# Expert phase: zero-filling the unused tail of the slot_rows DRAM scratch from the Pool queue

A Trainium2 kernel in raw Bass, reviewed for correctness before it was run.

## The reference

~~~python
import jax, jax.numpy as jnp
from jax import lax
import numpy as np
D_MODEL = 1024
BATCH = 1
SEQ = 1024
DEPTH = 1
DEC_BATCH = 8
DEC_SEQ = 8
PAST_LEN = 1024
PAGE_SIZE = 128
HEAD_DIM = 64
RWKV_HEADS = 4
RWKV_W = RWKV_HEADS * HEAD_DIM
W_LORA = 32
A_LORA = 32
G_LORA = 64
RWKV_PROJ = 3 * RWKV_W + W_LORA + A_LORA + G_LORA
GN_EPS = 64e-5
GMLP_GROUPS = 4
GMLP_W = GMLP_GROUPS * HEAD_DIM
CHUNK = 128
LN_EPS = 1e-5
SB_HEADS = 8
SB_W = SB_HEADS * HEAD_DIM
Q_BLOCK = 128
SB_BIAS_INIT = -6.0
D_MIX = RWKV_W + GMLP_W + SB_W
P_TOTAL = RWKV_PROJ + 2 * GMLP_W + 3 * SB_W
N_GROUPS = 4
EXPERTS_PER_GROUP = 4
N_EXPERTS = N_GROUPS * EXPERTS_PER_GROUP
TOP_K = 2
D_EXPERT = 256
N_MOD = 6
RMS_EPS = 1e-6
kernel_name = "hymba_rwkv7_gmlp_stickbreak_hmoe_step"
def rms_norm(x, g):
    x32 = x.astype(jnp.float32)
    y = x32 * lax.rsqrt(jnp.mean(x32 * x32, axis=-1, keepdims=True) + RMS_EPS)
    return (y * g.astype(jnp.float32)).astype(x.dtype)
def rwkv_step(S, inp):
    r, dec, k, v, a_vec, b_vec = inp
    Sa = jnp.einsum('bhij,bhj->bhi', S, a_vec)
    S = S * dec[:, :, None, :] + Sa[..., None] * b_vec[:, :, None, :] + v[..., None] * k[:, :, None, :]
    y = jnp.einsum('bhij,bhj->bhi', S, r)
    return S, y
def rwkv_mix(p, p_prev, S0, mu, w0, w_up, a0, a_up, g_up, k_k, k_a, r_k, ln_g, ln_b):
    B, T, _ = p.shape
    f32 = jnp.float32
    prev = jnp.concatenate([p_prev[:, None, :].astype(p.dtype), p[:, :-1]], axis=1)
    ps = p + mu * (prev - p)
    o = 3 * RWKV_W
    r = ps[..., 0:RWKV_W]
    k = ps[..., RWKV_W:2 * RWKV_W]
    v = ps[..., 2 * RWKV_W:o]
    wd = ps[..., o:o + W_LORA]
    ad = ps[..., o + W_LORA:o + W_LORA + A_LORA]
    gd = ps[..., o + W_LORA + A_LORA:]
    w = -jax.nn.softplus(-(w0 + jnp.tanh(wd) @ w_up).astype(f32)) - 0.5
    decay = jnp.exp(-jnp.exp(w))
    a = jax.nn.sigmoid((a0 + ad @ a_up).astype(f32))
    g = jax.nn.sigmoid(gd) @ g_up
    def heads(t):
        return t.astype(f32).reshape(B, T, RWKV_HEADS, HEAD_DIM)
    kk = heads(k * k_k)
    kk = kk * lax.rsqrt(jnp.maximum(jnp.sum(kk * kk, axis=-1, keepdims=True), 1e-24))
    ah = heads(a)
    kh = heads(k) * (1.0 + (ah - 1.0) * k_a.reshape(RWKV_HEADS, HEAD_DIM).astype(f32))
    rh, vh, dh = heads(r), heads(v), heads(decay)
    a_vec = -kk
    b_vec = kk * ah
    xs = tuple(jnp.swapaxes(t, 0, 1) for t in (rh, dh, kh, vh, a_vec, b_vec))
    S, y = lax.scan(rwkv_step, S0.astype(f32), xs)
    y = jnp.swapaxes(y, 0, 1)
    mean = jnp.mean(y, axis=-1, keepdims=True)
    var = jnp.mean(jnp.square(y - mean), axis=-1, keepdims=True)
    y = (y - mean) * lax.rsqrt(var + GN_EPS)
    y = y * ln_g.reshape(RWKV_HEADS, HEAD_DIM).astype(f32) + ln_b.reshape(RWKV_HEADS, HEAD_DIM).astype(f32)
    bonus = jnp.sum(rh * kh * r_k.astype(f32), axis=-1, keepdims=True) * vh
    out = ((y + bonus).reshape(B, T, RWKV_W) * g.astype(f32)).astype(p.dtype)
    return out, S.astype(S0.dtype), p[:, -1]
def gmlp_mix(u, v, ln_g, ln_b, ws, bs):
    B, T, _ = u.shape
    f32 = jnp.float32
    u = jax.nn.gelu(u)
    v = jax.nn.gelu(v).astype(f32).reshape(B, T, GMLP_GROUPS, HEAD_DIM)
    mean = jnp.mean(v, axis=-1, keepdims=True)
    var = jnp.mean(jnp.square(v - mean), axis=-1, keepdims=True)
    v = (v - mean) * lax.rsqrt(var + LN_EPS)
    v = v * ln_g.reshape(GMLP_GROUPS, HEAD_DIM).astype(f32) + ln_b.reshape(GMLP_GROUPS, HEAD_DIM).astype(f32)
    n_chunks = -(-T // CHUNK)
    pad = n_chunks * CHUNK - T
    vp = jnp.pad(v, ((0, 0), (0, pad), (0, 0), (0, 0))).reshape(B, n_chunks, CHUNK, GMLP_GROUPS, HEAD_DIM)
    wm = ws.astype(f32) * jnp.tril(jnp.ones((CHUNK, CHUNK), f32))
    mixed = jnp.einsum('gts,bnsgc->bntgc', wm, vp) + jnp.swapaxes(bs.astype(f32), 0, 1)[None, None, :, :, None]
    mixed = mixed.reshape(B, n_chunks * CHUNK, GMLP_W)[:, :T]
    y = (u.astype(f32) * mixed).astype(u.dtype)
    return y, v.reshape(B, T, GMLP_W).astype(u.dtype)
def sb_block(q, k, v, q_pos, k_pos, bias):
    f32 = jnp.float32
    z = jnp.einsum('bqhd,bkhd->bhqk', q.astype(f32), k.astype(f32)) * (HEAD_DIM ** -0.5)
    z = z + bias.astype(f32)[None, :, None, None]
    mask = k_pos[None, :] < q_pos[:, None]
    log_not = jnp.where(mask, jax.nn.log_sigmoid(-z), 0.0)
    shifted = jnp.concatenate([log_not[..., 1:], jnp.zeros_like(log_not[..., :1])], axis=-1)
    tail = lax.cumsum(shifted, axis=3, reverse=True)
    A = jnp.where(mask, jnp.exp(jax.nn.log_sigmoid(z) + tail), 0.0)
    return jnp.einsum('bhqk,bkhd->bqhd', A, v.astype(f32)).astype(q.dtype)
def sb_sweep(q, k_all, v_all, q_offset, bias):
    Tq = q.shape[1]
    outs = []
    for s0 in range(0, Tq, Q_BLOCK):
        s1 = min(s0 + Q_BLOCK, Tq)
        kend = q_offset + s1
        q_pos = q_offset + jnp.arange(s0, s1)
        k_pos = jnp.arange(kend)
        outs.append(sb_block(q[:, s0:s1], k_all[:, :kend], v_all[:, :kend], q_pos, k_pos, bias))
    return jnp.concatenate(outs, axis=1)
def hier_moe(h, rg_w, rg_b, re_w, re_b, wg, wu, wd):
    f32 = jnp.float32
    N = h.shape[0]
    pg = jax.nn.softmax((h @ rg_w + rg_b).astype(f32), axis=-1)
    pg_top, g_idx = lax.top_k(pg, 1)
    el = (h @ re_w + re_b).astype(f32).reshape(N, N_GROUPS, EXPERTS_PER_GROUP)
    el = jnp.take_along_axis(el, g_idx[:, :, None], axis=1)[:, 0]
    pe = jax.nn.softmax(el, axis=-1)
    pe_top, e_idx = lax.top_k(pe, TOP_K)
    pe_top = pe_top / jnp.sum(pe_top, axis=-1, keepdims=True)
    gate = pg_top * pe_top
    ids = g_idx * EXPERTS_PER_GROUP + e_idx
    dense_w = jnp.sum(jax.nn.one_hot(ids, N_EXPERTS, dtype=f32) * gate[..., None], axis=1)
    hid = jax.nn.silu(jnp.einsum('nd,edf->nef', h, wg)) * jnp.einsum('nd,edf->nef', h, wu)
    hid = hid * dense_w[:, :, None].astype(h.dtype)
    return jnp.einsum('nef,efd->nd', hid, wd)
def trunk_layer(x, c, lw, rwkv_S0, rwkv_shift0, past_k, past_v):
    B, T, _ = x.shape
    mod = (jax.nn.silu(c) @ lw['w_mod'] + lw['b_mod']).reshape(B, N_MOD, 1, D_MODEL)
    shift1, scale1, gate1, shift2, scale2, gate2 = (mod[:, i] for i in range(N_MOD))
    h = rms_norm(x, lw['norm1_g']) * (1.0 + scale1) + shift1
    p = h @ lw['w_in']
    o = RWKV_PROJ
    p_rwkv = p[..., :o]
    g_u = p[..., o:o + GMLP_W]
    g_v = p[..., o + GMLP_W:o + 2 * GMLP_W]
    o = o + 2 * GMLP_W
    q = p[..., o:o + SB_W].reshape(B, T, SB_HEADS, HEAD_DIM)
    k = p[..., o + SB_W:o + 2 * SB_W].reshape(B, T, SB_HEADS, HEAD_DIM)
    v = p[..., o + 2 * SB_W:o + 3 * SB_W].reshape(B, T, SB_HEADS, HEAD_DIM)
    y_rwkv, S_new, shift_new = rwkv_mix(p_rwkv, rwkv_shift0, rwkv_S0, lw['rwkv_mu'], lw['rwkv_w0'], lw['rwkv_w_up'],
                                        lw['rwkv_a0'], lw['rwkv_a_up'], lw['rwkv_g_up'], lw['rwkv_k_k'],
                                        lw['rwkv_k_a'], lw['rwkv_r_k'], lw['rwkv_ln_g'], lw['rwkv_ln_b'])
    y_gmlp, v_rows = gmlp_mix(g_u, g_v, lw['gmlp_ln_g'], lw['gmlp_ln_b'], lw['gmlp_ws'], lw['gmlp_bs'])
    if past_k is None:
        k_all, v_all, q_off = k, v, 0
    else:
        k_all = jnp.concatenate([past_k.astype(k.dtype), k], axis=1)
        v_all = jnp.concatenate([past_v.astype(v.dtype), v], axis=1)
        q_off = past_k.shape[1]
    y_sb = sb_sweep(q, k_all, v_all, q_off, lw['sb_bias']).reshape(B, T, SB_W)
    mixed = jnp.concatenate([y_rwkv, y_gmlp, y_sb], axis=-1) @ lw['w_out']
    x = x + gate1 * mixed
    h2 = rms_norm(x, lw['norm2_g']) * (1.0 + scale2) + shift2
    moe = hier_moe(h2.reshape(B * T, D_MODEL), lw['router_g_w'], lw['router_g_b'], lw['router_e_w'],
                   lw['router_e_b'], lw['exp_wg'], lw['exp_wu'], lw['exp_wd']).reshape(B, T, D_MODEL)
    x = x + gate2 * moe
    return x, S_new, shift_new, k, v, v_rows
def setup_inputs(seed: int = 0) -> dict:
    key = jax.random.key(seed)
    ks = iter(jax.random.split(key, 64))
    f32 = jnp.float32
    def nrm(shape, scale=1.0):
        return scale * jax.random.normal(next(ks), shape, f32)
    n_pages = PAST_LEN // PAGE_SIZE
    n_pool = (DEC_BATCH * n_pages * 5) // 4
    x_prompt = nrm((BATCH, SEQ, D_MODEL))
    x_sample = nrm((DEC_BATCH, DEC_SEQ, D_MODEL))
    cache_k = nrm((DEPTH, n_pool, PAGE_SIZE, SB_HEADS, HEAD_DIM))
    cache_v = nrm((DEPTH, n_pool, PAGE_SIZE, SB_HEADS, HEAD_DIM))
    page_table = jax.random.permutation(next(ks), n_pool)[:DEC_BATCH * n_pages].reshape(DEC_BATCH, n_pages).astype(jnp.int32)
    state_rwkv = nrm((DEPTH, DEC_BATCH, RWKV_HEADS, HEAD_DIM, HEAD_DIM), 0.1)
    state_rwkv_shift = nrm((DEPTH, DEC_BATCH, RWKV_PROJ))
    c_prompt = nrm((BATCH, D_MODEL))
    c_sample = nrm((DEC_BATCH, D_MODEL))
    b_mod = nrm((DEPTH, N_MOD, D_MODEL), 0.02).at[:, 2].add(1.0).at[:, 5].add(1.0).reshape(DEPTH, N_MOD * D_MODEL)
    return {
        'x_prompt': x_prompt,
        'x_sample': x_sample,
        'cache_k': cache_k,
        'cache_v': cache_v,
        'page_table': page_table,
        'state_rwkv': state_rwkv,
        'state_rwkv_shift': state_rwkv_shift,
        'c_prompt': c_prompt,
        'c_sample': c_sample,
        'norm1_g': 1.0 + nrm((DEPTH, D_MODEL), 0.02),
        'norm2_g': 1.0 + nrm((DEPTH, D_MODEL), 0.02),
        'w_mod': nrm((DEPTH, D_MODEL, N_MOD * D_MODEL), 0.1 * D_MODEL ** -0.5),
        'b_mod': b_mod,
        'w_in': nrm((DEPTH, D_MODEL, P_TOTAL), D_MODEL ** -0.5),
        'rwkv_mu': jax.random.uniform(next(ks), (DEPTH, RWKV_PROJ), f32),
        'rwkv_w0': jax.random.uniform(next(ks), (DEPTH, RWKV_W), f32, -6.5, -1.5),
        'rwkv_w_up': nrm((DEPTH, W_LORA, RWKV_W), 0.1),
        'rwkv_a0': nrm((DEPTH, RWKV_W), 0.1),
        'rwkv_a_up': nrm((DEPTH, A_LORA, RWKV_W), 0.1),
        'rwkv_g_up': nrm((DEPTH, G_LORA, RWKV_W), G_LORA ** -0.5),
        'rwkv_k_k': 0.85 + nrm((DEPTH, RWKV_W), 0.02),
        'rwkv_k_a': 1.0 + nrm((DEPTH, RWKV_W), 0.02),
        'rwkv_r_k': nrm((DEPTH, RWKV_HEADS, HEAD_DIM), 0.1),
        'rwkv_ln_g': 1.0 + nrm((DEPTH, RWKV_W), 0.02),
        'rwkv_ln_b': nrm((DEPTH, RWKV_W), 0.01),
        'gmlp_ln_g': 1.0 + nrm((DEPTH, GMLP_W), 0.02),
        'gmlp_ln_b': nrm((DEPTH, GMLP_W), 0.01),
        'gmlp_ws': nrm((DEPTH, GMLP_GROUPS, CHUNK, CHUNK), CHUNK ** -0.5),
        'gmlp_bs': 1.0 + nrm((DEPTH, GMLP_GROUPS, CHUNK), 0.02),
        'sb_bias': SB_BIAS_INIT + nrm((DEPTH, SB_HEADS), 0.3),
        'w_out': nrm((DEPTH, D_MIX, D_MODEL), D_MIX ** -0.5),
        'router_g_w': nrm((DEPTH, D_MODEL, N_GROUPS), D_MODEL ** -0.5),
        'router_g_b': nrm((DEPTH, N_GROUPS), 0.01),
        'router_e_w': nrm((DEPTH, D_MODEL, N_EXPERTS), D_MODEL ** -0.5),
        'router_e_b': nrm((DEPTH, N_EXPERTS), 0.01),
        'exp_wg': nrm((DEPTH, N_EXPERTS, D_MODEL, D_EXPERT), D_MODEL ** -0.5),
        'exp_wu': nrm((DEPTH, N_EXPERTS, D_MODEL, D_EXPERT), D_MODEL ** -0.5),
        'exp_wd': nrm((DEPTH, N_EXPERTS, D_EXPERT, D_MODEL), D_EXPERT ** -0.5),
        'final_g': 1.0 + nrm((D_MODEL,), 0.02),
    }
def reference(x_prompt, x_sample, cache_k, cache_v, page_table, state_rwkv, state_rwkv_shift, c_prompt, c_sample,
              norm1_g, norm2_g, w_mod, b_mod, w_in, rwkv_mu, rwkv_w0, rwkv_w_up, rwkv_a0, rwkv_a_up, rwkv_g_up,
              rwkv_k_k, rwkv_k_a, rwkv_r_k, rwkv_ln_g, rwkv_ln_b, gmlp_ln_g, gmlp_ln_b, gmlp_ws, gmlp_bs, sb_bias,
              w_out, router_g_w, router_g_b, router_e_w, router_e_b, exp_wg, exp_wu, exp_wd, final_g):
    B = x_prompt.shape[0]
    DB = x_sample.shape[0]
    n_pages = page_table.shape[1]
    xp, xs = x_prompt, x_sample
    kp_l, vp_l, ks_l, vs_l = [], [], [], []
    Sp_l, shp_l, Ss_l, shs_l, gv_l = [], [], [], [], []
    for l in range(DEPTH):
        lw = dict(norm1_g=norm1_g[l], norm2_g=norm2_g[l], w_mod=w_mod[l], b_mod=b_mod[l], w_in=w_in[l],
                  rwkv_mu=rwkv_mu[l], rwkv_w0=rwkv_w0[l], rwkv_w_up=rwkv_w_up[l], rwkv_a0=rwkv_a0[l],
                  rwkv_a_up=rwkv_a_up[l], rwkv_g_up=rwkv_g_up[l], rwkv_k_k=rwkv_k_k[l], rwkv_k_a=rwkv_k_a[l],
                  rwkv_r_k=rwkv_r_k[l], rwkv_ln_g=rwkv_ln_g[l], rwkv_ln_b=rwkv_ln_b[l], gmlp_ln_g=gmlp_ln_g[l],
                  gmlp_ln_b=gmlp_ln_b[l], gmlp_ws=gmlp_ws[l], gmlp_bs=gmlp_bs[l], sb_bias=sb_bias[l],
                  w_out=w_out[l], router_g_w=router_g_w[l], router_g_b=router_g_b[l], router_e_w=router_e_w[l],
                  router_e_b=router_e_b[l], exp_wg=exp_wg[l], exp_wu=exp_wu[l], exp_wd=exp_wd[l])
        S0 = jnp.zeros((B, RWKV_HEADS, HEAD_DIM, HEAD_DIM), xp.dtype)
        sh0 = jnp.zeros((B, RWKV_PROJ), xp.dtype)
        xp, Sp, shp, kp, vp, _ = trunk_layer(xp, c_prompt, lw, S0, sh0, None, None)
        past_k = cache_k[l][page_table].reshape(DB, n_pages * PAGE_SIZE, SB_HEADS, HEAD_DIM)
        past_v = cache_v[l][page_table].reshape(DB, n_pages * PAGE_SIZE, SB_HEADS, HEAD_DIM)
        xs, Ss, shs, ksm, vsm, gv = trunk_layer(xs, c_sample, lw, state_rwkv[l], state_rwkv_shift[l], past_k, past_v)
        kp_l.append(kp); vp_l.append(vp); ks_l.append(ksm); vs_l.append(vsm)
        Sp_l.append(Sp); shp_l.append(shp); Ss_l.append(Ss); shs_l.append(shs); gv_l.append(gv)
    y_prompt = rms_norm(xp, final_g)
    y_sample = rms_norm(xs, final_g)
    return (y_prompt, y_sample, jnp.stack(kp_l), jnp.stack(vp_l), jnp.stack(ks_l), jnp.stack(vs_l),
            jnp.stack(Sp_l), jnp.stack(shp_l), jnp.stack(Ss_l), jnp.stack(shs_l), jnp.stack(gv_l))
_drawn_inputs = setup_inputs
def setup_inputs(seed=0):
    import zlib
    import numpy as np
    out = dict(_drawn_inputs(seed))
    spreads = {}
    factors = {'rwkv_k_a': 2.732,
     'rwkv_ln_g': 13.311,
     'rwkv_ln_b': 28.096,
     'gmlp_ln_g': 9.445,
     'gmlp_ln_b': 18.769,
     'gmlp_bs': 15.047,
     'router_g_b': 29.675,
     'router_e_b': 18.908,
     'final_g': 23.597,
     'norm2_g': 4.328,
     'sb_bias': 30.856,
     'cache_k': 8.0,
     'cache_v': 8.0}
    for name, (base, spread) in spreads.items():
        noise = np.random.default_rng([zlib.crc32(name.encode()), seed]).standard_normal(out[name].shape)
        drawn = base * np.exp(spread * noise) if base else spread * noise
        out[name] = __import__('jax').numpy.asarray(drawn.astype(out[name].dtype))
    for name, factor in factors.items():
        out[name] = (out[name] * factor).astype(out[name].dtype)
    return out
~~~

## The kernel before

This version passed the check below.

Parts that the change does not touch are left out, as marked.

~~~python
from contextlib import ExitStack
import numpy as np
import concourse.bass as bass
from concourse import mybir
F32 = mybir.dt.float32
I32 = mybir.dt.int32
U32 = mybir.dt.uint32
ALU = mybir.AluOpType
ACT = mybir.ActivationFunctionType
AXX = mybir.AxisListType.X
P = 128
D = 1024
KT = D // P
SEQ, SB, ST = 1024, 8, 8
NS = SB * ST
TOK = SEQ + NS
NT = SEQ // P
COLS = ((0, 512), (512, 1024), (1024, TOK))
HD = 64
RW, RH = 256, 4
RPROJ = 896
RF = RPROJ // P
GW, GG = 256, 4
SBW, SH = 512, 8
OG = RPROJ
OQ = OG + 2 * GW
PAGE, NPAGE = 128, 8
NE, DE, NGR = 16, 256, 4
UNIT = 64
EU = -(-((2 * TOK + NE * (UNIT - 1)) // UNIT) // 2) * 2
C = 64
NC = SEQ // C
RMS_EPS, GN_EPS, LN_EPS = 1e-6, 64e-5, 1e-5
DECAY = float(np.exp(-0.5))
def each(eng, n, body, unroll=2):
    full = n // unroll
    if full > 1:
        with eng.Fori(0, full) as i:
            for u in range(unroll):
                body(i * unroll + u, u, i)
# ... lines 41 to 63 left out
class Phase:
# ... lines 65 to 74 left out
    def sb(self, name, shape, dt=F32):
        return self.ctx.enter_context(self.nc.sbuf_tensor(f"{self.name}_{name}", shape, dt))
    def ps(self, name, shape, dt=F32):
        return self.ctx.enter_context(self.nc.psum_tensor(f"{self.name}_{name}", shape, dt))
    def sem(self, name):
        self.semaphores.append(self.nc.alloc_semaphore(name=f"{self.name}_{name}"))
# ... lines 81 to 105 left out
MOD_COLS, MOD_M = 512, 32
MOD_WIDE = P // MOD_M * MOD_COLS
# ... lines 108 to 115 left out
def front(nc, T, keep):
    hT, v_sb, v_g, R, c_T, ident = (keep[x_] for x_ in ("hT", "v_sb", "v_g", "R", "c_T", "ident"))
    MR, RING, QUADS = SB + 1, 4, P // MOD_M
# ... lines 119 to 122 left out
    BY_DVE = 5
# ... lines 124 to 308 left out
BUILT = 2 * (2 * 4 + 1 + 4 + 1 + 4)
NORM_STEPS = 9
STAGED = 10
LN_STEPS = 20
CLIP = 20.0
STEPS = 21
def rwkv_project(nc, T, keep):
    hT, R = keep["hT"], keep["R"]
    w_view = T["w_in"].rearrange("(k p) n -> p k n", p=P)
    THIRDS = ((0, 363), (363, 726), (726, TOK))
# ... lines 319 to 453 left out
def rwkv_prepare(nc, T, keep, mod_rows):
    c_T = keep["c_T"]
    MR, QUADS, RING = SB + 1, P // MOD_M, 4
    WIDES = 6 * D // MOD_WIDE - 1
    SPLIT = (range(0, 3), range(3, 6), range(6, KT))
# ... lines 459 to 636 left out
def rwkv_chunks(nc, T, keep):
# ... lines 638 to 640 left out
    TURNS = NT + 1
    STEPS_OF_NORM = 6
    HALF = [slice(0, HD), slice(HD, P)]
    L_, N_ = 0, 1
    SAMPLED = 0
# ... lines 646 to 650 left out
    with Phase(nc, "rc") as ph:
        RING = 3
        A_T, BE_T, KE_T, V_T = range(4)
# ... lines 654 to 656 left out
        M = ph.sb("M", [P, 2, 2, 4, C])
        LkT = ph.sb("LkT", [P, 4, C])
        X, W = ph.sb("X", [P, 2, 4, C]), ph.sb("W", [P, 2, 4, C])
        U, U_s = ph.sb("U", [P, 2, 2, C]), ph.sb("U_s", [P, 2, C])
        S = ph.sb("S", [P, 2, 2, C])
# ... lines 662 to 681 left out
        with nc.Block() as block:
# ... lines 683 to 702 left out
            def _(pe):
# ... lines 704 to 761 left out
                def square(n, k):
                    L, N = pw[:, (k - 1) % RING, L_, :, :], pw[:, (k - 1) % RING, N_, :, :]
# ... lines 764 to 999 left out
            def _(dve):
                V = nc.vector
# ... lines 1002 to 1128 left out
def gated_mlp(nc, T, keep):
    hT, mT, v_g, ident = keep["hT"], keep["mT"], keep["v_g"], keep["ident"]
    G = GG * NT
# ... lines 1132 to 1255 left out
def attention(nc, T, keep):
# ... lines 1257 to 1259 left out
    WT, TT = 512, 512 // P
    THIRDS = ((0, 363), (363, 726), (726, TOK))
# ... lines 1262 to 1267 left out
    NST, NR, PAIRS = len(steps), SEQ // WT, SH // 2
    NB = 2 * NST
    SLOTS, BUF = 3, 4
    QK_PARTS, TOK_PARTS = 8, 3
    HALVES = [slice(0, HD), slice(HD, P)]
    LAST = slice(P - 32, P)
    with Phase(nc, "at") as ph:
# ... lines 1275 to 1280 left out
        A = ph.sb("A", [P, BUF, WT])
# ... lines 1282 to 1517 left out
def sampled_attention(nc, T, keep):
    mT, v_new, qs, ks = keep["mT"], keep["v_new"], keep["qs"], keep["ks"]
    ident, neg_from, neg_ones = keep["ident"], keep["neg_from"], keep["neg_ones"]
    FT, HC = SBW // P, SH * ST
    TWO = 2 * ST
    GROUP = P // FT
    HALF = NPAGE // 2
    group = lambda f, n=GROUP: slice(f * GROUP, f * GROUP + n)
    used_rows = ident[:, :].rearrange("p (f c) -> p f c", f=FT)[:, :, 0:TWO]
    with Phase(nc, "sa") as ph:
# ... lines 1528 to 1552 left out
        with nc.Block() as block:
            @block.sync
            def _(sp):
# ... lines 1556 to 1558 left out
                def load(b, u, r):
                    wait_apart(sp, g["turned"], b * NPAGE + NPAGE, g["passed"])
                    pages = [sp.value_load(table[0:1, bass.ds(b * NPAGE + n, 1)], min_val=0, max_val=79) for n in range(NPAGE)]
                    for n, page in enumerate(pages):
                        sp.dma_start(k[:, u, n, :], T["cache_k"][bass.ds(page, 1), :, :].squeeze(0)).then_inc(k_loaded[u], 16)
                    wait_apart(sp, g["values_done"], b + 1, g["passed"])
                    for n, page in enumerate(pages):
                        sp.dma_start(v[:, u, n, :], T["cache_v"][bass.ds(page, 1), :, :].squeeze(0)).then_inc(v_loaded[u], 16)
                each(sp, SB, load)
            @block.gpsimd
            def _(pool):
# ... lines 1570 to 1576 left out
                def stage(b, u, r):
                    wait_apart(pool, g["rows_done"], 2 * b + 2, g["stage_passed"])
                    nc.gpsimd.tensor_copy(q_seq[:, u, :, :], q_all[:, bass.ds(b, 1), :, :].squeeze(1)).then_inc(g["q_staged"], 1)
                pool.wait_ge(g["masked"], 3)
                pool.wait_ge(g["q_ready"], 3)
                each(pool, SB, stage)
            @block.tensor
            def _(pe):
# ... lines 1585 to 1666 left out
                both(0, 0, 0, first=True)
                with pe.Fori(0, (SB - 2) // 2) as i:
                    both(i * 2 + 1, 1, i)
                    both(i * 2 + 2, 0, i + 1)
# ... lines 1671 to 1711 left out
            def _(dve):
# ... lines 1713 to 1773 left out
                def weights_in(b, u):
                    dve.wait_ge(g["cum_done"], b + 3)
                    dve.wait_ge(g["a_done"], b + 1)
                    nc.vector.tensor_tensor(a_in[:, u], ps_z[:, u], bc(bias2[:, bass.ds(b, 1), :].squeeze(1), 1, NPAGE),
                                            ALU.add).then_inc(g["a_in_done"], 1)
                def keep_rows(b):
# ... lines 1780 to 1782 left out
                def keep_output(b):
                    dve.wait_ge(g["y_turned"], b + 2)
                    for x_ in range(2):
                        rows, at = slice(x_ * HD, x_ * HD + HD), slice(x_ * ST, (x_ + 1) * ST)
                        nc.vector.tensor_tensor(mT[rows, KT - FT:KT, bass.ds(b * ST + SEQ, ST)], ps_o[rows, :, at],
                                                y_new[rows, :, bass.ds(b, 1), at].squeeze(2), ALU.add).then_inc(g["y_kept"], 1)
                def keep_scores(b, half):
                    dve.wait_ge(g["rows_done"], 2 * b + half + 1 + 4)
# ... lines 1791 to 1802 left out
                both(0, 0, 0, first=True)
                with dve.Fori(0, (SB - 2) // 2) as i:
                    both(i * 2 + 1, 1, i)
                    both(i * 2 + 2, 0, i + 1)
# ... lines 1807 to 1810 left out
def out_project(nc, T, keep, mod_rows, h2_rows):
    mT, x1, logits, ident = keep["mT"], keep["x1"], keep["logits"], keep["ident"]
    NL = NGR + NE
    with Phase(nc, "op") as ph:
# ... lines 1815 to 1830 left out
        with nc.Block() as block:
            @block.sync
            def _(sp):
# ... lines 1834 to 1843 left out
                def store(n, u, r):
                    m = rows_of(n)
                    sp.wait_ge(s["h2_done"], n + 1)
                    sp.dma_start(h2_rows[bass.ds(n * P, m), :], h2[0:m, u, :]).then_inc(stored[u], 16)
                each(sp, NT + 1, store)
            @block.gpsimd
            def _(pool):
                pool.sem_inc(s["product_done"], 2)
                def stage(n, u, r):
                    m = rows_of(n)
                    pool.wait_ge(s["product_done"], n + 1)
                    nc.gpsimd.tensor_copy(m_t[:, u, :, 0:m], mT[:, :, bass.ds(n * P, m)]).then_inc(s["staged"], 1)
                each(pool, 2, stage)
                for what, dst in ((2, gate), (4, gain), (3, shift)):
                    load_mod_sampled(pool, dst["s"], mod_rows, what, s["mod_s_loaded"])
                with pool.Fori(1, NT // 2) as i:
                    for u in range(2):
                        stage(i * 2 + u, u, i)
# ... lines 1862 to 1890 left out
                def both(n, u, r):
                    turn(n, u)
                    product(n + 2, u, 0)
                    route(n, u)
                    product(n + 2, u, 1)
                for n in range(2):
                    product(n, n, 0)
                    product(n, n, 1)
                each(pe, NT - 2, both)
                both(NT - 2, 0, 0)
                for n in (NT - 1, NT):
                    turn(n, n % 2)
                    route(n, n % 2)
            @block.scalar
            def _(act):
                act.dma_start(g[:, :], T["norm2_g"].to_broadcast([P, D])).then_inc(s["r_loaded"], 16)
                act.dma_start(br[:, 0:NGR], T["router_g_b"].to_broadcast([P, NGR])).then_inc(s["mod_loaded"], 16)
                act.dma_start(br[:, NGR:], T["router_e_b"].to_broadcast([P, NE])).then_inc(s["mod_loaded"], 16)
                act.sem_inc(s["ht_kept"], 1)
                def stats(n, u, r):
                    m = rows_of(n)
                    act.wait_ge(s["x1_done"], n + 1)
                    nc.scalar.activation(squares[0:m, u, :], x1[0:m, bass.ds(n, 1), :].squeeze(1), ACT.Square,
                                         accum_out=ss[0:m, u:u + 1]).then_inc(s["sq_done"], 1)
                    act.wait_ge(s["ms_done"], n + 1)
                    nc.scalar.activation(rt[0:m, u:u + 1], ms[0:m, u:u + 1], ACT.Sqrt).then_inc(s["rt_done"], 1)
                def evacuate(n, u, r):
                    m = rows_of(n)
                    act.wait_ge(s["turned"], n + 1)
                    act.wait_ge(s["routed"], n + 1)
                    nc.scalar.activation(ht[:, :, 0:m], ps_h[:, :, 0:m], ACT.Copy).then_inc(s["ht_kept"], 1)
                ahead(act, NT + 1, stats, evacuate, back_first=True)
            @block.vector
            def _(dve):
                dve.sem_inc(s["gated_done"], 2)
                for u in range(2):
                    dve.sem_inc(stored[u], 16)
                dve.sem_inc(s["logits_kept"], 1)
                dve.sem_inc(s["routed"], 1)
                nc.vector.memset(logits[:, NT, :], 0.0).then_inc(s["gains"], 1)
                dve.wait_ge(s["r_loaded"], 48)
                dve.wait_ge(s["mod_loaded"], 16 * 5)
                nc.vector.scalar_tensor_tensor(gain["p"][:, :], gain["p"][:, :], 1.0, g[:, :],
                                               ALU.add, ALU.mult).then_inc(s["gains"], 1)
                dve.wait_ge(s["gains"], 2)
                dve.wait_ge(s["x_loaded"], 32)
                def norm(n, u, r):
                    m = rows_of(n)
                    group = "s" if m == NS else "p"
                    if group == "s":
                        dve.wait_ge(s["mod_s_loaded"], 3 * SB * 16)
                        nc.vector.scalar_tensor_tensor(gain["s"][:, :], gain["s"][:, :], 1.0, g[0:NS, :],
                                                       ALU.add, ALU.mult).then_inc(s["gains"], 1)
                        dve.wait_ge(s["gains"], 3)
                    x = x1[0:m, bass.ds(n, 1), :].squeeze(1)
                    dve.wait_ge(s["product_done"], n + 3)
                    nc.vector.tensor_tensor(gated[0:m, u, :], ps_o[0:m, u, :], gate[group][0:m, :], ALU.mult).then_inc(s["gated_done"], 1)
                    dve.wait_ge(s["gated_done"], n + 3)
                    nc.vector.tensor_tensor(x, x, gated[0:m, u, :], ALU.add).then_inc(s["x1_done"], 1)
                    dve.wait_ge(s["sq_done"], n + 1)
                    nc.vector.tensor_scalar(ms[0:m, u:u + 1], ss[0:m, u:u + 1], 1.0 / D, RMS_EPS,
                                            ALU.mult, ALU.add).then_inc(s["ms_done"], 1)
                    dve.wait_ge(s["rt_done"], n + 1)
                    nc.vector.reciprocal(rstd[0:m, u:u + 1], rt[0:m, u:u + 1]).then_inc(s["rstd_done"], 1)
                    dve.wait_ge(s["rstd_done"], n + 1)
                    dve.wait_ge(stored[u], r * 16 + 16)
                    nc.vector.scalar_tensor_tensor(h2[0:m, u, :], x, rstd[0:m, u:u + 1], gain[group][0:m, :],
                                                   ALU.mult, ALU.mult).then_inc(s["scaled"], 1)
                    dve.wait_ge(s["scaled"], n + 1)
                    nc.vector.tensor_tensor(h2[0:m, u, :], h2[0:m, u, :], shift[group][0:m, :], ALU.add).then_inc(s["h2_done"], 1)
                def keep_logits(n, u, r):
                    m = rows_of(n)
                    dve.wait_ge(s["routed"], n + 2)
                    nc.vector.tensor_tensor(logits[0:m, bass.ds(n, 1), :].squeeze(1), ps_l[0:m, :], br[0:m, :],
                                            ALU.add).then_inc(s["logits_kept"], 1)
                ahead(dve, NT + 1, norm, keep_logits)
def experts(nc, T, keep, h2_rows, slot_rows):
    logits, slots, gates, neg_ones = keep["logits"], keep["slots"], keep["gates"], keep["neg_ones"]
    ident, unit_expert = keep["ident"], keep["expert"]
    N, EG = NT + 1, NE // NGR
    MAX_TILES = -(-TOK // UNIT)
    FK, ROUNDS = DE // P, EU // 2
    HALVES = [slice(0, UNIT), slice(UNIT, P)]
    PICKED, PLACED, HOT, EXPERT = 34, 54, 61, 68
    LOG_UNIT = UNIT.bit_length() - 1
    def last_round(eng):
        eng.wait_ge(keep["routed"], 1)
        return eng.value_load(unit_expert[0:1, EU:EU + 1], min_val=(2 * TOK // UNIT + 1) // 2 - 1, max_val=ROUNDS - 1)
    def unit_of(u, r, last):
        return r + last + 1 if u else r
    def rounds(eng, last, first, body):
        with eng.Fori(first, ROUNDS - 1) as r:
            with eng.If(last > r):
                body(r)
    with Phase(nc, "ex") as ph:
        low_first = ph.sb("low_first", [P, EG])
        before = ph.sb("before", [P, P])
        experts_before = ph.sb("experts_before", [P, NE, NE])
        starts, tiles_at, rows_at = ph.sb("starts", [P, MAX_TILES]), ph.sb("tiles_at", [P, EU]), ph.sb("rows_at", [P, UNIT])
        token_i, token_f = ph.sb("token_i", [P, N], I32), ph.sb("token_f", [P, N])
        gl, el = ph.sb("gl", [P, N, EG]), ph.sb("el", [P, N, EG])
        top, total, pg, two = (ph.sb(x_, [P, N]) for x_ in ("top", "total", "pg", "two"))
        key, pick_g = ph.sb("key", [P, N, EG]), ph.sb("pick_g", [P, N, EG])
        picks = ph.sb("picks", [P, N, 2, EG])
        tmp = ph.sb("tmp", [P, N, NGR, EG])
        chosen, place = ph.sb("chosen", [P, N * 2, NE]), ph.sb("place", [P, N * 2, NE])
        run, same = ph.sb("run", [P, NE, N * 2 + 1]), ph.sb("same", [P, NE, N * 2 + 1])
        counts = ph.sb("counts", [P, NE, N * 2 + 1])
        tiles, first = ph.sb("tiles", [P, NE]), ph.sb("first", [P, NE])
        cmp1, cmp2, cmp3 = ph.sb("cmp1", [P, NE, MAX_TILES]), ph.sb("cmp2", [P, NE, NE]), ph.sb("cmp3", [P, EU, NE])
        slot_f, expert_f = ph.sb("slot_f", [P, N * 2]), ph.sb("expert_f", [P, EU + 1])
        slot_i, part_i = ph.sb("slot_i", [P, N * 2], I32), ph.sb("part_i", [P, 2, N * 2], I32)
        part_f = ph.sb("part_f", [P, 2, N * 2])
        unit_token, row_hot = ph.sb("unit_token", [P, N * 2, EU]), ph.sb("row_hot", [P, N * 2, UNIT])
        used, cmp4 = ph.sb("used", [P, 1]), ph.sb("cmp4", [P, EU // 2 - 1])
        iota_i, iota_j, iota_r = ph.sb("iota_i", [P, EU], I32), ph.sb("iota_j", [P, MAX_TILES], I32), ph.sb("iota_r", [P, UNIT], I32)
        w1, wd = ph.sb("w1", [P, 2, 2, KT, DE]), ph.sb("wd", [P, 2, FK, D])
        token, here = ph.sb("token", [P, EU], U32), ph.sb("here", [P, 1], U32)
        x, xt = ph.sb("x", [P, D]), ph.sb("xt", [P, KT, P])
        hid, hid_T = ph.sb("hid", [P, 2, DE]), ph.sb("hid_T", [P, FK, UNIT])
        y = ph.sb("y", [P, 2, D // 2])
        ps_x, ps_g = ph.ps("ps_x", [P, KT, P]), ph.ps("ps_g", [P, 2, 2 * DE])
        ps_h, ps_y = ph.ps("ps_h", [P, FK, P]), ph.ps("ps_y", [P, 2, D // 2])
        ps_before, ps_total = (ps_y[:, x_, 0:NE * N * 2].rearrange("p (e n) -> p e n", e=NE) for x_ in range(2))
        ps_tokens = ps_h[:, :, :].rearrange("p k c -> p (k c)")[:, 0:EU]
        built, did, exped, counted, tabled = (ph.sem(x_) for x_ in ("built", "did", "exped", "counted", "tabled"))
        keep["routed"] = ph.sem("routed")
        names = ("turned x_kept tokens_kept here gu_done gated upped hid_turned half_kept hid_kept down_done y_kept "
                 "gathered passed turn_passed x_free all_stored")
        s = {x_: ph.sem(x_) for x_ in names.split()}
        w1_loaded, wd_loaded, stored = ([ph.sem(f"{x_}{u}") for u in range(2)] for x_ in ("w1_loaded", "wd_loaded", "stored"))
        with nc.Block() as block:
            @block.sync
            def _(sp):
                last = last_round(sp)
                def expert_of(unit):
                    return sp.value_load(unit_expert[0:1, bass.ds(unit, 1)], min_val=0, max_val=NE - 1)
                def unless_held(u, r, load, skip):
                    e = expert_of(unit_of(u, r, last))
                    if isinstance(r, int) and r == 0:
                        load(e)
                        return
                    with sp.If(e != expert_of(unit_of(u, r, last) - 1)):
                        load(e)
                    with sp.Else():
                        skip()
                def load_w1(u, r):
                    def load(e):
                        for x_, name in enumerate(("exp_wg", "exp_wu")):
                            sp.dma_start(w1[:, u, x_, :, :],
                                         T[name][bass.ds(e, 1), :, :].squeeze(0).rearrange("(p k) f -> p k f", k=KT)).then_inc(w1_loaded[u], 16)
                    wait_apart(sp, s["gu_done"], r * 2 + u + 1, s["passed"])
                    unless_held(u, r, load, lambda: sp.sem_inc(w1_loaded[u], 32))
                def load_wd(u, r):
                    def load(e):
                        sp.dma_start(wd[:, u, :, :], T["exp_wd"][bass.ds(e, 1), :, :].squeeze(0).rearrange("(p k) d -> p k d", k=FK)
                                     ).then_inc(wd_loaded[u], 16)
                    wait_apart(sp, s["down_done"], r * 2 + u + 1, s["passed"])
                    unless_held(u, r, load, lambda: sp.sem_inc(wd_loaded[u], 16))
                def both(r):
                    load_w1(1, r)
                    load_wd(0, r)
                    load_w1(0, r + 1)
                    load_wd(1, r)
                load_w1(0, 0)
                both(0)
                rounds(sp, last, 1, both)
                load_w1(1, last)
                load_wd(0, last)
                load_wd(1, last)
            @block.gpsimd
            def _(pool):
                nc.gpsimd.memset(before[:, :], -1.0).then_inc(built, 1)
                nc.gpsimd.memset(experts_before[:, :, :], 1.0).then_inc(built, 1)
                nc.gpsimd.iota(token_i[:, :], pattern=[[P, N]], base=0, channel_multiplier=1).then_inc(built, 1)
                nc.gpsimd.iota(iota_i[:, :], pattern=[[1, EU]], base=0, channel_multiplier=0).then_inc(built, 1)
                nc.gpsimd.iota(iota_j[:, :], pattern=[[UNIT, MAX_TILES]], base=0, channel_multiplier=0).then_inc(built, 1)
                nc.gpsimd.iota(iota_r[:, :], pattern=[[1, UNIT]], base=0, channel_multiplier=0).then_inc(built, 1)
                pool.wait_ge(built, 6)
                nc.gpsimd.affine_select(out=before[:, :], in_=before[:, :], compare_op=ALU.is_gt, fill=0.0, base=0,
                                        pattern=[[1, P]], channel_multiplier=-1).then_inc(built, 1)
                nc.gpsimd.affine_select(out=experts_before[:, :, :], in_=experts_before[:, :, :], compare_op=ALU.is_gt,
                                        fill=0.0, base=0, pattern=[[1, NE], [-1, NE]], channel_multiplier=0).then_inc(built, 1)
                nc.gpsimd.memset(same[:, :, :], 1.0).then_inc(built, 1)
                pool.wait_ge(built, 9)
                nc.gpsimd.memset(same[:, :, 0:1], 0.0).then_inc(built, 1)
                nc.gpsimd.memset(counts[:, :, 0:1], 0.0).then_inc(built, 1)
                last = last_round(pool)
                pool.wait_ge(keep["h2_stored"][0], 16 + 16 * (NT // 2 + 1))
                pool.wait_ge(keep["h2_stored"][1], 16 + 16 * (NT // 2))
                pool.wait_ge(s["tokens_kept"], 1)
                def gather(r):
                    wait_apart(pool, s["turned"], r + 1, s["x_free"])
                    for u, rows in enumerate(HALVES):
                        nc.gpsimd.tensor_copy(here[rows, :], token[rows, bass.ds(unit_of(u, r, last), 1)]).then_inc(s["here"], 1)
                    wait_apart(pool, s["here"], r * 2 + 2, s["x_free"])
                    nc.gpsimd.indirect_dma_start(x[:, :], None, h2_rows, bass.IndirectOffsetOnAxis(
                        ap=here[:, 0:1], axis=0)).then_inc(s["gathered"], 16)
                gather(0)
                rounds(pool, last, 1, gather)
                gather(last)
            @block.tensor
            def _(pe):
                pe.wait_ge(built, 8)
                pe.wait_ge(did, PICKED)
                for out, w in ((ps_before, before), (ps_total, neg_ones)):
                    nc.tensor.matmul(out, w[:, :], chosen[:, :, :].rearrange("p n e -> p e n"), start=True, stop=True).then_inc(counted, 1)
                pe.wait_ge(did, HOT)
                for n in range(N):
                    for c in range(2):
                        m, at = rows_of(n), n * 2 + c
                        for rows in HALVES:
                            final = nc.tensor.matmul(ps_tokens[rows], row_hot[0:m, at, :], unit_token[0:m, at, :], start=(at == 0),
                                                    stop=(at == 2 * N - 1), skip_group_check=True)
                final.then_inc(tabled, 1)
                last = last_round(pe)
                pe.sem_inc(s["turned"], 1)
                pe.sem_inc(s["gu_done"], 2)
                pe.sem_inc(s["down_done"], 2)
                def turn(r):
                    pe.wait_ge(s["gathered"], r * 16 + 16)
                    wait_apart(pe, s["x_kept"], r + 1, s["turn_passed"])
                    for k in range(KT):
                        final = nc.tensor.transpose(ps_x[:, k, :], x[:, :].rearrange("t (p k) -> t k p", k=KT)[:, k, :], ident[:, :])
                    final.then_inc(s["turned"], 1)
                def gate_up(i, u, r):
                    pe.wait_ge(w1_loaded[u], r * 32 + 32)
                    pe.wait_ge(s["x_kept"], r + 2)
                    pe.wait_ge(s["gated"], i + 1)
                    pe.wait_ge(s["upped"], i + 1)
                    for k in range(KT):
                        for x_, rows in enumerate(HALVES):
                            final = nc.tensor.matmul(ps_g[rows, u, 0:DE], xt[:, k, HALVES[u]], w1[:, u, x_, k, :], start=(k == 0), stop=(k == KT - 1))
                    final.then_inc(s["gu_done"], 1)
                def turn_hidden(i, u):
                    pe.wait_ge(s["gated"], i + 3)
                    pe.wait_ge(s["upped"], i + 3)
                    pe.wait_ge(s["hid_kept"], i + 1)
                    for k in range(FK):
                        final = nc.tensor.transpose(ps_h[:, k, :], hid[:, u, :].rearrange("t (p k) -> t k p", k=FK)[:, k, :], ident[:, :])
                    final.then_inc(s["hid_turned"], 1)
                def down(i, u, r):
                    pe.wait_ge(wd_loaded[u], r * 16 + 16)
                    pe.wait_ge(s["hid_kept"], i + 2)
                    pe.wait_ge(s["y_kept"], i + 1)
                    for k in range(FK):
                        for x_, rows in enumerate(HALVES):
                            final = nc.tensor.matmul(ps_y[rows, u, :], hid_T[:, k, :], wd[:, u, k, x_ * (D // 2):(x_ + 1) * (D // 2)],
                                                    start=(k == 0), stop=(k == FK - 1))
                    final.then_inc(s["down_done"], 1)
                turn(0)
                gate_up(0, 0, 0)
                gate_up(1, 1, 0)
                pe.wait_ge(s["tokens_kept"], 1)
                turn_hidden(0, 0)
                def both(r):
                    turn(r + 1)
                    for u in range(2):
                        i = r * 2 + u
                        down(i, u, r)
                        turn_hidden(i + 1, (u + 1) % 2)
                        gate_up(i + 2, u, r + 1)
                rounds(pe, last, 0, both)
                down(last * 2, 0, last)
                turn_hidden(last * 2 + 1, 1)
                down(last * 2 + 1, 1, last)
            @block.scalar
            def _(act):
                for i, (t, after) in enumerate(((gl, 6), (el, 16))):
                    act.wait_ge(did, after)
                    nc.scalar.activation(t[:, :, :], t[:, :, :], ACT.Exp).then_inc(exped, 1)
                last = last_round(act)
                act.sem_inc(s["y_kept"], 2)
                act.sem_inc(s["gated"], 2)
                for u in range(2):
                    act.sem_inc(stored[u], 32)
                def front(i, u, r):
                    act.wait_ge(s["gu_done"], i + 3)
                    act.wait_ge(s["hid_turned"], i + 1)
                    nc.scalar.activation(hid[0:UNIT, u, :], ps_g[0:UNIT, u, 0:DE], ACT.Silu).then_inc(s["gated"], 1)
                def back(i, u, r):
                    act.wait_ge(s["down_done"], i + 3)
                    act.wait_ge(stored[u], r * 32 + 32)
                    nc.scalar.activation(y[:, u, :], ps_y[:, u, :], ACT.Copy).then_inc(s["y_kept"], 1)
                    act.wait_ge(s["y_kept"], i + 3)
                    for x_, rows in enumerate(HALVES):
                        act.dma_start(slot_rows[bass.ds(unit_of(u, r, last) * UNIT, UNIT), x_ * (D // 2):(x_ + 1) * (D // 2)],
                                      y[rows, u, :]).then_inc(stored[u], 16)
                def both(r):
                    for u in range(2):
                        back(r * 2 + u, u, r)
                        front(r * 2 + u + 2, u, r + 1)
                front(0, 0, 0)
                front(1, 1, 0)
                rounds(act, last, 0, both)
                back(last * 2, 0, last)
                back(last * 2 + 1, 1, last)
                for u in range(2):
                    wait_apart(act, stored[u], last * 32 + 64, s["all_stored"])
            @block.vector
            def _(dve):
                count = [0]
                def step(ins):
                    count[0] += 1
                    ins.then_inc(did, 1)
                    dve.wait_ge(did, count[0])
                V = nc.vector
                def pick(out, values, best):
                    step(V.tensor_tensor(key[:, :, :], values, bc(best, 2, EG), ALU.is_equal))
                    step(V.tensor_tensor(key[:, :, :], key[:, :, :], bc(low_first[:, :], 1, N), ALU.mult))
                    step(V.tensor_reduce(two[:, :], key[:, :, :], axis=AXX, op=ALU.max))
                    step(V.tensor_tensor(out, key[:, :, :], bc(two[:, :], 2, EG), ALU.is_equal))
                for e in range(EG):
                    step(V.memset(low_first[:, e:e + 1], float(EG - e)))
                step(V.tensor_reduce(top[:, :], logits[:, :, 0:NGR], axis=AXX, op=ALU.max))
                step(V.tensor_tensor(gl[:, :, :], logits[:, :, 0:NGR], bc(top[:, :], 2, NGR), ALU.subtract))
                dve.wait_ge(exped, 1)
                step(V.tensor_reduce(total[:, :], gl[:, :, :], axis=AXX, op=ALU.add))
                step(V.tensor_reduce(top[:, :], gl[:, :, :], axis=AXX, op=ALU.max))
                pick(pick_g[:, :, :], gl[:, :, :], top[:, :])
                el4 = logits[:, :, NGR:].rearrange("p n (g e) -> p n g e", e=EG)
                step(V.tensor_tensor(tmp[:, :, :, :], el4, bc(pick_g[:, :, :], 3, EG), ALU.mult))
# ... lines 2213 to 2247 left out
                step(V.tensor_tensor(place[:, :, :], by_choice(run[:, :, 0:2 * N]), by_choice(ps_before), ALU.subtract))
                step(V.scalar_tensor_tensor(place[:, :, :], bc(first[:, :], 1, 2 * N), float(UNIT), place[:, :, :], ALU.mult, ALU.add))
                step(V.tensor_tensor(place[:, :, :], place[:, :, :], chosen[:, :, :], ALU.mult))
                step(V.tensor_reduce(slot_f[:, :], place[:, :, :], axis=AXX, op=ALU.add))
# ... lines 2252 to 2254 left out
                step(V.tensor_scalar(part_i[:, 0, :], slot_i[:, :], LOG_UNIT, None, ALU.logical_shift_right))
                step(V.tensor_scalar(part_i[:, 1, :], slot_i[:, :], UNIT - 1, None, ALU.bitwise_and))
                step(V.tensor_copy(part_f[:, :, :], part_i[:, :, :]))
                step(V.tensor_tensor(row_hot[:, :, :], bc(part_f[:, 1, :], 2, UNIT), bc(rows_at[:, :], 1, 2 * N), ALU.is_equal))
                step(V.tensor_tensor(unit_token[:, :, :], bc(part_f[:, 0, :], 2, EU), bc(tiles_at[:, :], 1, 2 * N), ALU.is_equal))
                for c in range(2):
# ... lines 2261 to 2284 left out
                def up(i, u):
                    dve.wait_ge(s["gu_done"], i + 3)
                    dve.wait_ge(s["hid_turned"], i + 1)
                    nc.vector.tensor_copy(hid[UNIT:P, u, :], ps_g[UNIT:P, u, 0:DE]).then_inc(s["upped"], 1)
                def keep_hidden(i):
                    dve.wait_ge(s["hid_turned"], i + 3)
                    dve.wait_ge(s["down_done"], i + 2)
                    nc.vector.tensor_copy(hid_T[:, :, :], ps_h[:, :, 0:UNIT]).then_inc(s["half_kept"], 1)
                    dve.wait_ge(s["half_kept"], i + 1)
                    nc.vector.tensor_tensor(hid_T[:, :, :], hid_T[:, :, :], ps_h[:, :, UNIT:P], ALU.mult).then_inc(s["hid_kept"], 1)
                keep_x(0)
                up(0, 0)
# ... lines 2297 to 2305 left out
                keep_hidden(last * 2 + 1)
def combine(nc, T, keep, mod_rows, slot_rows):
    x1, slots, gates = keep["x1"], keep["slots"], keep["gates"]
    with Phase(nc, "cb") as ph:
# ... lines 2310 to 2319 left out
        with nc.Block() as block:
            @block.gpsimd
            def _(pool):
                for n in range(NT + 1):
                    m = rows_of(n)
                    for c, rows in enumerate((rows0, rows1)):
                        nc.gpsimd.indirect_dma_start(rows[0:m, n, :], None, slot_rows, bass.IndirectOffsetOnAxis(
                            ap=slots[0:m, n * 2 + c:n * 2 + c + 1], axis=0)).then_inc(gathered[n], 16)
            @block.sync
# ... lines 2329 to 2396 left out
def build(nc, T, scratch):
    keep = {}
    mod_rows = scratch("mod_rows", [SB + 1, 6 * D])
    h2_rows, slot_rows = scratch("h2_rows", [TOK, D]), scratch("slot_rows", [EU * UNIT, D])
    with Phase(nc, "all") as whole:
        for name in ("ident", "head_ones", "neg_from", "neg_ones"):
# ... lines 2403 to 2437 left out
        out_project(nc, T, keep, mod_rows, h2_rows)
        experts(nc, T, keep, h2_rows, slot_rows)
        combine(nc, T, keep, mod_rows, slot_rows)
INPUTS = ['x_prompt', 'x_sample', 'cache_k', 'cache_v', 'page_table', 'state_rwkv', 'state_rwkv_shift', 'c_prompt',
          'c_sample', 'norm1_g', 'norm2_g', 'w_mod', 'b_mod', 'w_in', 'rwkv_mu', 'rwkv_w0', 'rwkv_w_up', 'rwkv_a0',
# ... lines 2443 to 2445 left out
SHAPES = {'x_prompt': (SEQ, D), 'x_sample': (NS, D), 'cache_k': (80, PAGE, SBW), 'cache_v': (80, PAGE, SBW),
# ... lines 2447 to 2451 left out
OUTPUTS = [('y_prompt', (SEQ, D), (1, SEQ, D)), ('y_sample', (NS, D), (SB, ST, D)),
# ... lines 2453 to 2457 left out
def program(nc, inputs):
    arrays, T = {}, {}
    for name in INPUTS:
# ... lines 2461 to 2463 left out
        T[name] = nc.dram_tensor(f"in_{name}", a.shape, mybir.dt.from_np(a.dtype), kind="ExternalInput").ap()
    for name, shape, _ in OUTPUTS:
        T[name] = nc.dram_tensor(f"out_{name}", shape, F32, kind="ExternalOutput").ap()
    def scratch(name, shape, dt=F32):
        return nc.dram_tensor(name, tuple(shape), dt, kind="Internal").ap()
# ... lines 2469 to 2478 left out
~~~

## The change

The number of expert rounds depends on the routing, so units past the last used round are never computed and their rows of `slot_rows` stay unwritten. This version gives every row of the scratch a defined value. Pool clears an SBUF tile `zeros` once. After its gathers it walks rounds 1 to `ROUNDS - 1`, stores 128 zero rows for each round past `last`, credits the semaphore for the others, and waits for all of them before the phase ends.

~~~diff
--- before.py
+++ after.py
@@ -2007,9 +2007,10 @@
         w1, wd = ph.sb("w1", [P, 2, 2, KT, DE]), ph.sb("wd", [P, 2, FK, D])
         token, here = ph.sb("token", [P, EU], U32), ph.sb("here", [P, 1], U32)
         x, xt = ph.sb("x", [P, D]), ph.sb("xt", [P, KT, P])
         hid, hid_T = ph.sb("hid", [P, 2, DE]), ph.sb("hid_T", [P, FK, UNIT])
-        y = ph.sb("y", [P, 2, D // 2])
+        y, zeros = ph.sb("y", [P, 2, D // 2]), ph.sb("zeros", [P, D])
+        zeros_ready, zeros_stored = ph.sem("zeros_ready"), ph.sem("zeros_stored")
         ps_x, ps_g = ph.ps("ps_x", [P, KT, P]), ph.ps("ps_g", [P, 2, 2 * DE])
         ps_h, ps_y = ph.ps("ps_h", [P, FK, P]), ph.ps("ps_y", [P, 2, D // 2])
         ps_before, ps_total = (ps_y[:, x_, 0:NE * N * 2].rearrange("p (e n) -> p e n", e=NE) for x_ in range(2))
         ps_tokens = ps_h[:, :, :].rearrange("p k c -> p (k c)")[:, 0:EU]
@@ -2074,8 +2075,10 @@
                 nc.gpsimd.memset(same[:, :, :], 1.0).then_inc(built, 1)
                 pool.wait_ge(built, 9)
                 nc.gpsimd.memset(same[:, :, 0:1], 0.0).then_inc(built, 1)
                 nc.gpsimd.memset(counts[:, :, 0:1], 0.0).then_inc(built, 1)
+                nc.gpsimd.memset(zeros[:, :], 0.0).then_inc(zeros_ready, 1)
+                pool.wait_ge(zeros_ready, 1)
                 last = last_round(pool)
                 pool.wait_ge(keep["h2_stored"][0], 16 + 16 * (NT // 2 + 1))
                 pool.wait_ge(keep["h2_stored"][1], 16 + 16 * (NT // 2))
                 pool.wait_ge(s["tokens_kept"], 1)
@@ -2088,8 +2091,14 @@
                         ap=here[:, 0:1], axis=0)).then_inc(s["gathered"], 16)
                 gather(0)
                 rounds(pool, last, 1, gather)
                 gather(last)
+                with pool.Fori(1, ROUNDS) as r:
+                    with pool.If(r > last):
+                        pool.dma_start(slot_rows[bass.ds(r * 2 * UNIT, 2 * UNIT), :], zeros[:, :]).then_inc(zeros_stored, 16)
+                    with pool.Else():
+                        pool.sem_inc(zeros_stored, 16)
+                pool.wait_ge(zeros_stored, (ROUNDS - 1) * 16)
             @block.tensor
             def _(pe):
                 pe.wait_ge(built, 8)
                 pe.wait_ge(did, PICKED)
~~~

## The check

The check is the build for the chip, then a run in the instruction-level simulator with its race detector on. The run must end, and the outputs must be finite and agree with the reference within bounds. The ways it can end:

A. it passes
B. a data race: two accesses to the same memory (SBUF, PSUM or DRAM) that nothing orders, a PSUM bank conflict among them
C. a semaphore race: a wait that different increments can meet, or an increment or clear that is not ordered with a wait and can change what the wait sees
D. deadlock or hang: instructions wait on each other for ever, whether the build finds the cycle, the simulator stops, or the run times out
E. NaN or inf turns up in an output or on the way
F. wrong values: finite, but they differ from the reference by more than the check allows
G. a read of memory that was never written or still holds another tile's data, or an access out of bounds
H. the build refuses the kernel: no space, an operand or instruction that the hardware rules do not allow, or a check of the builder such as low-precision accumulation
I. the chip stops the program with an error

## The review, before the run

**Overlap in DRAM between the zero stores and the expert results.** This is the largest risk, because nothing orders Pool's stores against ScalarE's stores to `slot_rows`. They must therefore touch different rows.
- The constants are `TOK` = 1088, 2·1088 + 16·63 = 3184, and 3184 // 64 = 49, which rounds up to `EU` = 50. So `ROUNDS` = 25 and `last` lies in 16..24.
- ScalarE writes units given by `return r + last + 1 if u else r`. For r = 0..last these are 0..last and last+1..2·last+1, so rows below (2·last+2)·64.
- Pool writes `bass.ds(r * 2 * UNIT, 2 * UNIT)` only under `r > last`. Its first row is (last+1)·128, which equals (2·last+2)·64.
- The two ranges meet exactly and do not overlap. With last = 16, ScalarE ends at row 2175 and Pool starts at row 2176.
- Existing ScalarE stores for u = 0 and u = 1 already run unordered at register-held addresses in the same tensor, and that version passed. The detector therefore appears to compare real addresses.

**Bounds and shapes.** The largest r is 24, giving rows 3072..3199 of 3200. Source `zeros` is [128, 1024] fp32 and the destination is 128 rows of 1024 fp32, so there is no cast. Safe.

**The `zeros` tile.** One Pool memset writes it, and `pool.wait_ge(zeros_ready, 1)` stands before any DMA is issued. It is never written again, so several stores may read it together. The final wait keeps it alive until every store has landed. Safe.

**Count on `zeros_stored`.** `Fori(1, ROUNDS)` makes 24 trips. Each trip adds 16, by DMA or by `pool.sem_inc(zeros_stored, 16)`.
- The total is 384 on every path, and the wait is (25 − 1)·16 = 384. Round 0 needs no trip, since last is at least 16.
- Up to eight DMAs can share the semaphore in flight. The only wait asks for the full total, so no partial set of completions can meet it.
- At last = 24 no DMA runs and the credits alone reach 384.
- Credits come first in loop order. Mixing a DMA and an engine credit on one semaphore follows `sp.sem_inc(w1_loaded[u], 32)`. There the DMA is issued from SP; here it is issued from Pool, which is new.

**Deadlock.** The added code waits only on Pool's own memset and its own DMAs. It runs after `gather(last)`, so PE already has all its gathers. The early memset delays Pool without adding a dependence on another engine. Safe.

**Control flow.** `rounds` already places an `If` comparing `last` with the loop variable inside a `Fori` on Pool. SP already uses `Else` within such a loop. `r > last` compares the same kinds of value. `last` stays live, as `gather(last)` shows.

**Later readers.** `combine` gathers from `slot_rows` on Pool, the same engine that waited for 384. Its indices point at assigned slots, which all lie in used units. The zero rows therefore cannot change an output, and numerics are untouched.

**PSUM.** No bank is touched. The aliases `ps_before`, `ps_total` and `ps_tokens` keep their layout.

**SBUF space.** `zeros` costs 4 KiB per partition. The tiles declared in this phase come to about 87 KiB before the change, 48 KiB of it in `w1` and `wd`.
- `x1` adds about 36 KiB.
- If both `hT` and `mT` were still held at about 34 KiB each, the sum with `zeros` would be near 195 KiB plus small tiles. The Trainium skill's page on SBUF gives about 208 KiB usable on trn2.
- The allocation code is not shown, so this cannot be closed completely, but it looks adequate.

**Least trust.** The place is the `If`/`Else` loop with its mixed credits on `zeros_stored`, followed by the unseen SBUF margin. The arithmetic of the loop closes for every value of `last`.

Chances: A 87%, B 3%, C 3%, D 1%, E 0.5%, F 0.5%, G 1%, H 3.5%, I 0.5%.

Forecast: A.

## The result

The version failed with a data race.

~~~text
RaceCondition: Single-core race (core 0)
WRITE(ex_zeros) without proper synchronization with prior op READ(op_h2) that updates all_h2_stored1 to 80, but this WRITE only waited on all_h2_stored1 >= 64. The prior op is SDMA packets on HWDGE queue of SP (qSPDynamicHW) engines 0,1,2,3,4,5,6,7,8,9,10,11,12,13,14,15 (#273 on engine 0).
Prior Instruction I-9994 :  SP DMACopy out=[dt.float32@h2_rows_set:R[SP_tmp_9992][[1024, 128], [1, 1024]], R64[SP_bcreg1_lo:SP_bcreg1_hi]] in=[dt.float32@op_h2_set+1024:[[2048, 128], [1, 1024]], R64[SP_bcreg1_lo:SP_bcreg1_hi]] queue=qSPDynamicHW mode=Copy oob_is_err=True cce_op=AluOpType.bypass single_packet=False ant_dge_precooked=True  update:S[all_h2_stored1]+=16
Current Instruction I-10947 :  PL Memset out=[dt.float32@ex_zeros_set:[[1024, 128], [1, 1024]]] mode=Const constant=0  update:S[ex_zeros_ready]++1
~~~

## The repair

A later version passed the same check. Against the failing version:

~~~diff
--- before.py
+++ after.py
@@ -2052,58 +2052,59 @@
                     load_w1(1, r)
                     load_wd(0, r)
                     load_w1(0, r + 1)
                     load_wd(1, r)
                 load_w1(0, 0)
                 both(0)
                 rounds(sp, last, 1, both)
                 load_w1(1, last)
                 load_wd(0, last)
+                sp.wait_ge(zeros_ready, 1)
+                with sp.Fori(1, ROUNDS) as r:
+                    with sp.If(r > last):
+                        sp.dma_start(slot_rows[bass.ds(r * 2 * UNIT, 2 * UNIT), :], zeros[:, :]).then_inc(zeros_stored, 16)
+                    with sp.Else():
+                        sp.sem_inc(zeros_stored, 16)
                 load_wd(1, last)
+                sp.wait_ge(zeros_stored, (ROUNDS - 1) * 16)
             @block.gpsimd
             def _(pool):
                 nc.gpsimd.memset(before[:, :], -1.0).then_inc(built, 1)
                 nc.gpsimd.memset(experts_before[:, :, :], 1.0).then_inc(built, 1)
                 nc.gpsimd.iota(token_i[:, :], pattern=[[P, N]], base=0, channel_multiplier=1).then_inc(built, 1)
                 nc.gpsimd.iota(iota_i[:, :], pattern=[[1, EU]], base=0, channel_multiplier=0).then_inc(built, 1)
                 nc.gpsimd.iota(iota_j[:, :], pattern=[[UNIT, MAX_TILES]], base=0, channel_multiplier=0).then_inc(built, 1)
                 nc.gpsimd.iota(iota_r[:, :], pattern=[[1, UNIT]], base=0, channel_multiplier=0).then_inc(built, 1)
                 pool.wait_ge(built, 6)
                 nc.gpsimd.affine_select(out=before[:, :], in_=before[:, :], compare_op=ALU.is_gt, fill=0.0, base=0,
                                         pattern=[[1, P]], channel_multiplier=-1).then_inc(built, 1)
                 nc.gpsimd.affine_select(out=experts_before[:, :, :], in_=experts_before[:, :, :], compare_op=ALU.is_gt,
                                         fill=0.0, base=0, pattern=[[1, NE], [-1, NE]], channel_multiplier=0).then_inc(built, 1)
                 nc.gpsimd.memset(same[:, :, :], 1.0).then_inc(built, 1)
                 pool.wait_ge(built, 9)
                 nc.gpsimd.memset(same[:, :, 0:1], 0.0).then_inc(built, 1)
                 nc.gpsimd.memset(counts[:, :, 0:1], 0.0).then_inc(built, 1)
-                nc.gpsimd.memset(zeros[:, :], 0.0).then_inc(zeros_ready, 1)
-                pool.wait_ge(zeros_ready, 1)
                 last = last_round(pool)
                 pool.wait_ge(keep["h2_stored"][0], 16 + 16 * (NT // 2 + 1))
                 pool.wait_ge(keep["h2_stored"][1], 16 + 16 * (NT // 2))
                 pool.wait_ge(s["tokens_kept"], 1)
                 def gather(r):
                     wait_apart(pool, s["turned"], r + 1, s["x_free"])
                     for u, rows in enumerate(HALVES):
                         nc.gpsimd.tensor_copy(here[rows, :], token[rows, bass.ds(unit_of(u, r, last), 1)]).then_inc(s["here"], 1)
                     wait_apart(pool, s["here"], r * 2 + 2, s["x_free"])
                     nc.gpsimd.indirect_dma_start(x[:, :], None, h2_rows, bass.IndirectOffsetOnAxis(
                         ap=here[:, 0:1], axis=0)).then_inc(s["gathered"], 16)
                 gather(0)
+                nc.gpsimd.memset(zeros[:, :], 0.0).then_inc(zeros_ready, 1)
+                pool.wait_ge(zeros_ready, 1)
                 rounds(pool, last, 1, gather)
                 gather(last)
-                with pool.Fori(1, ROUNDS) as r:
-                    with pool.If(r > last):
-                        pool.dma_start(slot_rows[bass.ds(r * 2 * UNIT, 2 * UNIT), :], zeros[:, :]).then_inc(zeros_stored, 16)
-                    with pool.Else():
-                        pool.sem_inc(zeros_stored, 16)
-                pool.wait_ge(zeros_stored, (ROUNDS - 1) * 16)
             @block.tensor
             def _(pe):
                 pe.wait_ge(built, 8)
                 pe.wait_ge(did, PICKED)
                 for out, w in ((ps_before, before), (ps_total, neg_ones)):
                     nc.tensor.matmul(out, w[:, :], chosen[:, :, :].rearrange("p n e -> p e n"), start=True, stop=True).then_inc(counted, 1)
                 pe.wait_ge(did, HOT)
                 for n in range(N):
                     for c in range(2):
~~~

## Which parts matter

Each of these was run through the same check:

- only the part of the repair at lines 2061 to 2062 (from `load_wd(1, last)`) of the failing version: failed with a data race, as before
- only the part of the repair at lines 2079 to 2080 (from `nc.gpsimd.memset(zeros[:, :], 0.0).then_inc(zeros_ready, 1)`) of the failing version: read memory that it had not written, or went out of bounds ("RuntimeError: Attempt to read data for sbuf tensor ex_zeros (id: 208) accessed memory that's potentially conflicting with /   - op_h2 (line 76, ")
- only the part of the repair at lines 2093 to 2100 (from `rounds(pool, last, 1, gather)`) of the failing version: failed with a data race, as before
- the repair without its part at lines 2061 to 2062 (from `load_wd(1, last)`) of the failing version: passed the check
- the repair without its part at lines 2079 to 2080 (from `nc.gpsimd.memset(zeros[:, :], 0.0).then_inc(zeros_ready, 1)`) of the failing version: failed with a data race, as before
- the repair without its part at lines 2093 to 2100 (from `rounds(pool, last, 1, gather)`) of the failing version: read memory that it had not written, or went out of bounds ("RuntimeError: Attempt to read data for sbuf tensor ex_zeros (id: 208) accessed memory that's potentially conflicting with /   - op_h2 (line 76, ")

## Why

**The fault.** The race is about the bytes under `zeros`, which belonged to the previous phase. `sb` allocates each tile with `self.ctx.enter_context(self.nc.sbuf_tensor(...))`, so a later phase can receive the same SBUF. The tool shows that the bytes of `ex_zeros` overlap those of `op_h2`. The last stores out of `op_h2` may still be in flight when the expert phase starts.

**Order of events.** In `out_project`, SP issues the `h2` stores, each ending in `.then_inc(stored[u], 16)`. DVE first credits `stored[1]` with 16.
- `each(sp, NT + 1, store)` covers n = 0..8. The u = 1 stores are n = 1, 3, 5, 7, and they raise the semaphore to 32, 48, 64 and 80.
- The store that "updates all_h2_stored1 to 80" is therefore n = 7, reading `h2[:, 1, :]`. This agrees with the printed source `op_h2_set+1024`.
- DVE waits only before reusing a half: `dve.wait_ge(stored[u], r * 16 + 16)`. For n = 7 that is 3·16 + 16 = 64, the "64" in the message. It covers the store of n = 5, not that of n = 7.

No later tile uses half 1, so inside `out_project` no printed wait asks for 80 on `stored[1]`. That wait stands in the next phase, on Pool: `pool.wait_ge(keep["h2_stored"][1], 16 + 16 * (NT // 2))`, which is 80. The change put `nc.gpsimd.memset(zeros[:, :], 0.0)` above it. Pool can then write the bytes while the DMA still reads them.

**What cures it.** The cure is moving the memset below the two `h2_stored` waits. The repair does this in two parts: it deletes the early memset (lines 2079 to 2080) and adds one after `gather(0)` (inside 2093 to 2100). By then Pool has waited for 96 and 80, the full counts for both halves. This is real ordering, not a silenced check.

The partial runs agree:
- With the early memset still in place, the race stayed in all three such runs, including the two that also had the late memset.
- With the early memset gone and no late one, the check failed on a read of `ex_zeros` conflicting with `op_h2`. The zero stores had no data written for them.
- With both memset parts but without the SP part (2061 to 2062), the check passed.

So moving the zero stores from Pool to SP has nothing to do with the race. In the variant that passed without the SP part, the Pool loop is gone too, so no zero store is issued at all. The check does not need those rows.

**Smallest repair.** For the race it is enough to move the memset and its wait below the two `h2_stored` waits. Not run on its own.

**Not settled.** No run shows whether the Pool store loop would pass once the memset is moved. The printed text does not show whether `zeros` also overlaps half 0, whose last store (n = 8, to 96) DVE likewise does not await. The earlier Pool memsets and iotas in this phase were not reported. Presumably their tiles lie on other bytes, but the addresses are not printed.

## On a chip

It could do harm: if the memset overtook the store of tile n = 7, some of rows 896..1023 of `h2_rows` would be zeros and the experts would compute from them. The Trainium skill's page on DMA says that only the full completion increment means a transfer has landed, and no wait for it precedes the memset. Several instructions separate the two, so whether the race is ever lost on a chip is a matter of timing that nothing shown measures.

## The review in hindsight

The review missed the fault and gave B 3%. The step that went wrong is "One Pool memset writes it, and `pool.wait_ge(zeros_ready, 1)` stands before any DMA is issued. It is never written again". It followed `zeros` forward from its first write and assumed, without asking, that the bytes were idle before it. The race hunt was spent on `slot_rows` in DRAM.

The deadlock step, right about deadlock, came close: "The early memset delays Pool without adding a dependence on another engine. Safe." The missing dependence was the fault. The SBUF step counted capacity but not earlier owners of the space.

The printed code held the evidence of the hazard, though not the addresses that make `zeros` overlap `h2`. `sb` scopes tiles to a phase. The context of the diff shows `pool.wait_ge(keep["h2_stored"][0], ...)` and its twin just below the new memset. A semaphore kept across phases and awaited here says that stores from `h2` can outlive `out_project`. Counting `stored[1]` gives a last value of 80 against DVE's largest wait of 64, so one store out of half 1 may still be open when the phase begins.

## What to carry to other kernels

When a change adds a tile to a phase that reuses SBUF, ask which earlier tile may have held those bytes and which wait closes the last DMA that reads them. A ring's reuse waits leave the last store of each slot open; compare the final semaphore value with the largest wait that precedes the new write. If a wait for an earlier phase's stores stands below the new write, the write is too early wherever its bytes overlap the source of those stores and no other wait orders the two. An early, harmless-looking memset needs this check as much as a late one does.
